# A change to a kernel

A Trainium2 kernel in raw Bass. Each change is traced through the code before it is run; then its result is given, and at the end why.

## The inputs

From the reference program:

~~~python
D_MODEL = 1024
BATCH = 1
SEQ = 512
DEPTH = 4
N_MIXERS = 3
N_A = (DEPTH + 2) // 3
N_B = (DEPTH + 1) // 3
N_C = DEPTH // 3
D_RNN = 1280
A_HEADS = 16
A_HEAD_DIM = D_RNN // A_HEADS
A_CONV = 4
LRU_C = 8.0
D_SGU = D_MODEL
SGU_CHUNK = 128
SGU_GROUPS = 8
SGU_GROUP_DIM = D_SGU // SGU_GROUPS
D_CONV = D_MODEL
C_CONV = 3
D_FF = 4 * D_MODEL
EPS = 1e-6
DEPTH_2 = 1
HEAD_DIM = 64
RWKV_HEADS = 16
RWKV_DIM = RWKV_HEADS * HEAD_DIM
DECAY_LORA = 64
AAA_LORA = 64
GATE_LORA = 160
GN_EPS = HEAD_DIM * 1e-5
RWKV_IN = 3 * RWKV_DIM + DECAY_LORA + AAA_LORA + GATE_LORA
DIL_GROUPS = ((128, 1), (512, 4), (2048, 16))
HEADS_PER_GROUP = 4
ATTN_HEADS = 3 * HEADS_PER_GROUP
ATTN_DIM = ATTN_HEADS * HEAD_DIM
ATTN_OUT_DIM = HEADS_PER_GROUP * HEAD_DIM
IN_SPLITS = (RWKV_DIM, RWKV_DIM, RWKV_DIM, DECAY_LORA, AAA_LORA, GATE_LORA,
             ATTN_DIM, ATTN_DIM, ATTN_DIM, D_MODEL, D_MODEL)
N_IN = RWKV_IN + 3 * ATTN_DIM + 2 * D_MODEL
MEM_LEN = 256
XATTN_HEADS = 4
def setup_inputs(seed=0):
    out = dict(first_inputs(seed))
    for name, value in second_inputs(seed + 1).items():
        if name != "x":
            out[name + "_2"] = value
    return out
def setup_inputs(seed=0):
    import zlib
    import numpy as np
    out = dict(_drawn_inputs(seed))
    spreads = {}
    factors = {'a_gate_a_b': 3.317,
     'norm_mix_g_2': 4.253,
     'a0_2': 4.094,
     'gn_w_2': 8.0,
     'gn_b_2': 8.0,
     'norm_x_g_2': 8.0,
     'norm_mem_g_2': 8.0,
     'norm_ffn_g_2': 11.236,
     'norm_final_g_2': 7.452}
    for name, (base, spread) in spreads.items():
        noise = np.random.default_rng([zlib.crc32(name.encode()), seed]).standard_normal(out[name].shape)
        drawn = base * np.exp(spread * noise) if base else spread * noise
        out[name] = __import__('jax').numpy.asarray(drawn.astype(out[name].dtype))
    for name, factor in factors.items():
        out[name] = (out[name] * factor).astype(out[name].dtype)
    return out
~~~

## The kernel

This version passes the check below. Parts that the changes do not touch are left out, as marked.

~~~python
import math
from contextlib import ExitStack
import concourse.bass as bass
from concourse import mybir
ALU = mybir.AluOpType
ACT = mybir.ActivationFunctionType
AX = mybir.AxisListType
F32 = mybir.dt.float32
F32R = mybir.dt.float32r
P = 128
T = 512
D = 1024
ND = D // P
FF = 4 * D
DRNN = 1280
NR = DRNN // P
HDA = 80
# ... lines 18 to 20 left out
CH = 64
# ... lines 22 to 26 left out
BAND = [(i, o) for o in range(5) for i in range(o * P // HDA * HDA // P, -(-(-(-(o + 1) * P // HDA) * HDA) // P))]
class Stage:
    def __init__(self, name, w, groups, upg, kb, col, row0=0, rhs="x", kind="plain", period=None, swap=False,
                 n=T, only1=False, hook=False):
        self.name, self.w, self.groups, self.upg, self.kb, self.col, self.row0 = name, w, groups, upg, kb, col, row0
        self.rhs, self.kind, self.period, self.swap, self.n, self.only1, self.hook = rhs, kind, period, swap, n, only1, hook
class At:
    def __init__(self, st, i, c, half):
        self.j, self.st, self.c, self.i, self.half_i = i + c, st, c, i, half
    def unit(self, s):
        return self.i * self.st.upg + (self.st.u0 + self.c * self.st.upg + s)
# ... lines 38 to 41 left out
    def group(self):
        return self.i + (self.st.g0 + self.c)
    def pair(self):
        return (self.st.g0 + self.c) % 2
# ... lines 46 to 60 left out
def build(nc, a, out):
# ... lines 62 to 82 left out
    ident = pers("ident", [P, P])
    ones = pers("ones", [P, P])
    headones = pers("headones", [P, P])
    rs = pers("rs", [P, T])
    acc = pers("acc", [P, T])
    tmp = pers("tmp", [P, 2, T + 8])
    hf = pers("hf", [P, 2, T])
    sq = hf
    sd = hf
    prm = [pers(f"prm{i}", [P, P]) for i in range(4)]
    small = pers("small", [P, 64])
# ... lines 94 to 99 left out
    def at(name, kib, shape, dt=F32, base_at=None):
        n = 4
        for s in shape[1:]:
            n *= s
        off = (ARENA if base_at is None else base_at) + int(kib * KIB)
        assert base_at is not None or off + n <= LIMIT, (name, off + n, LIMIT)
        return nc.alloc_sbuf_tensor_at(name, shape, dt, offset=off)
    hh = at("hh", 0, [P, 16, T], F32R)
    hl = at("hl", 32, [P, 16, T], F32R)
    yh = at("yh", 40, [P, NR, T], F32R)
    yl = at("yl", 60, [P, NR, T], F32R)
    xtok = at("xtok", 0, [P, 4, D])
    rows = at("rows", 16, [P, 4, P])
    acc1 = at("acc1", 92, [P, T])
    ga = at("ga", 0, [P, NR, T])
    xc = at("xc", 20, [P, NR, T])
    ra = at("ra", 40, [P, NR, T])
    ig = at("ig", 60, [P, NR, T])
# ... lines 118 to 129 stand in the diff
    qT = at("qT", 0, [P, 6, T])
    kT = at("kT", 12, [P, 6, T])
    vt = at("vt", 24, [P, 4, 768])
    dist = at("dist", 36, [P, 9, P])
    sc = at("sc", 41, [P, 3, 768])
    pt = at("pt", 50, [P, 2, 6, P])
    I32 = mybir.dt.int32
# ... lines 137 to 186 left out
    ps = [ctx.enter_context(nc.psum_tensor(f"ps{i}", [P, T], F32)) for i in range(8)]
# ... lines 188 to 195 left out
    units = sem("units_multiplied")
    evac = sem("tiles_evacuated")
    acted = sem("tiles_acted")
    pooled = sem("pool_done")
    squared = sem("squares_ready")
    split = sem("operands_split")
    ssum = sem("square_sums")
    rooted = sem("roots_ready")
    chain = sem("vector_chain")
    S = {}
    def s(name):
        if name not in S:
            S[name] = sem(name)
        return S[name]
    stages = {}
    order = []
    count = dict(u=0, g=0, a=0, q=0, t=0, n=0)
    def stage(name, *args, **kw):
        st = Stage(name, *args, **kw)
        st.u0, st.g0, st.a0, st.q0, st.t0, st.n0 = (count[k] for k in "ugaqtn")
        st.norm = (count["q"], count["n"] - 1)
        back = {"x": ND, "h": 16, "y": 5 * st.upg if st.upg == 2 else ND, "m": None, "g": None}[st.rhs]
        st.need0 = count["t"] - back if (st.hook or st.rhs in "hy") and back else None
# ... lines 219 to 225 stand in the diff
        count["u"] += st.groups * st.upg
        count["g"] += st.groups
        count["a"] += {"relu": tiles, "fin": tiles, "gelu": tiles, "gelusq": tiles, "sigm": tiles, "spill": tiles, "y": tiles}.get(st.kind, 0) + kw.get("extra_a", 0)
        count["q"] += {"relu": tiles, "fin": tiles + 1, "last": tiles + 1, "gelusq": tiles + 1}.get(st.kind, 0)
        count["t"] += {"relu": tiles, "fin": tiles}.get(st.kind, 0)
        count["n"] += {"fin": 1, "last": 1, "gelusq": 1}.get(st.kind, 0)
        if st.nosplit:
            st.kind = "fin"
        stages[name] = st
        order.append(st)
        return st
    def tiles_split(name, n):
        stages[name] = (count["t"], count["a"])
        count["t"] += n
        count["a"] += n
    lin = lambda c0: (lambda j: j * 256 + c0)
    def norm_from_pool(name):
        stages[name] = (count["q"], count["n"], count["a"], count["t"])
# ... lines 244 to 248 left out
    G_MIX, G_MLP, G_FIN, G_B, G_MIX2, G_X, G_MEM, G_FFN, G_FIN2 = 0, 32, 64, 72, 80, 88, 96, 104, 112
    G_MID, G_SQ = 120, 100
    gain = lambda c: (0, c)
    def mlp(name, w1, w2, g):
        for h in range(2):
            stage(f"{name}_up{h}", w1, 8, 1, 8, lin(h * 2048), kind="relu", hook=h == 0)
            stage(f"{name}_down{h}", w2, 4, 2, 8, lin(0), row0=h * 16, rhs="h", kind="fin" if h else "resid")
            stages[f"{name}_down{h}"].gain = g
    for l in range(4):
        kind, j = l % 3, l // 3
        if kind == 0:
            w = a["a_w_in"][j]
            stage(f"l{l}_branch", w, 5, 1, 8, lin(DRNN), kind="conv4", hook=True)
            stage(f"l{l}_gate", w, 5, 1, 8, lin(0), kind="agate")
# ... lines 263 to 271 stand in the diff
            tiles_split(f"l{l}_mix", ND)
            stage(f"l{l}_out", a["c_w_out"][0], 4, 1, 8, lin(0), rhs="y", kind="fin")
        stages[f"l{l}_out"].gain = G_MLP + 8 * l
        mlp(f"l{l}_mlp", a["mlp_w1"][l], a["mlp_w2"][l], G_MIX + 8 * (l + 1) if l < 3 else None)
        if l == 3:
            stages["l3_mlp_down1"].gain = G_MID
    w2nd = a["w_in_2"][0]
    Q0 = 3 * D + 288
    stage("q", w2nd, 3, 1, 8, lin(Q0), kind="scale", hook=True)
    stage("k", w2nd, 3, 1, 8, lin(Q0 + 768), kind="scale")
    stage("v", w2nd, 3, 1, 8, lin(Q0 + 1536), kind="tok", swap=True)
    stage("memk", a["xa_wkv_2"][0], 4, 1, 8, lin(0), rhs="m", kind="memk", n=MEM)
    stage("memv", a["xa_wkv_2"][0], 4, 1, 8, lin(D), rhs="m", kind="memv", swap=True)
    stage("gates", w2nd, 6, 1, 8, lin(Q0 + 2304), kind="spill").first = 0
# ... lines 286 to 310 left out
    def sp_stage(sp, st):
        def body(p, first):
            for su in range(st.upg):
                w, r, kb, c = weights(st, p.j, su)
# ... lines 315 to 318 left out
                sp.wait_ge(lower, p.unit(su) + 1)
# ... lines 320 to 323 left out
                sp.dma_start(raw[:, p.slot(su), 0:kb], src).then_inc(landed[p.slot(su)], 16)
        run_groups(sp, st, body)
    def act_split(act, p, su):
        act.wait_ge(landed[p.slot(su)], p.turn(su) * 16 + 16)
        act.wait_ge(units, p.unit(su) + 1)
# ... lines 329 to 332 left out
        nc.scalar.activation(wh[:, p.slot(su), 0:n], raw[:, p.slot(su), 0:n], ACT.Copy).then_inc(upper, 1)
    def dve_split(dve, p, su):
        dve.wait_ge(upper, p.unit(su) + 1)
        n = rows_of(p.unit(su))
        nc.vector.tensor_tensor(wl[:, p.slot(su), 0:n], raw[:, p.slot(su), 0:n], wh[:, p.slot(su), 0:n],
                                ALU.subtract).then_inc(lower, 1)
# ... lines 339 to 343 left out
    def pe_stage(pe, st):
        operands = srcs[st.rhs]
        need = (lambda k: st.need0 + k + 1) if st.need0 is not None else None
        def body(p, first):
            banks = [ps[2 * p.pair()], ps[2 * p.pair() + 1]]
            ops = operands
            pe.wait_ge(evac, p.group() * 2 + 2)
            for su in range(st.upg):
                slot = p.slot(su)
                kb = st.kb if st.kind != "merge" else (2, 8)[p.c // 4]
                pe.wait_ge(lower, p.unit(su) + 3)
                k0 = su * kb
                terms = ((wh, 0), (wh, 1), (wl, 0))
                if st.swap:
                    nt = 4 if st.rhs == "x" else 2
                    for tt in range(nt):
                        bank = banks[tt // (nt // 2)]
                        o = bank[:, tt % (nt // 2) * 256:tt % (nt // 2) * 256 + 256]
                        for k in range(kb):
                            if need and tt == 0 and p.c == 0:
                                pe.wait_ge(split, need(k))
# ... lines 365 to 367 left out
                    last.then_inc(units, 1)
                    continue
                mts = (1,) if st.kind == "lora" and p.c == 1 else (0, 1)
                for k in range(kb):
# ... lines 372 to 379 left out
                    if st.kind == "g2":
                        pe.wait_ge(s("side_split"), k + 1)
                        at_ = slice(96 * k, P)
                    if need and (p.c < 1 or st.kind == "merge" and p.c == 4) and not (st.kind == "merge" and p.c < 4):
                        pe.wait_ge(split, need(kk))
# ... lines 385 to 387 left out
                        pe_pairs_within(pe, p.c)
                    if st.name == "gates2" and k == 4:
                        pe_pairs_within(pe, 12 + p.c)
                    for mt in mts:
                        for n_, (wt, oi) in enumerate(terms):
                            last = nc.tensor.matmul(banks[mt][:, 0:st.n], wt[at_, slot, k, mt * P:mt * P + P],
                                                    ops[oi][at_, kk, 0:st.n],
# ... lines 395 to 400 stand in the diff
                    pe.wait_ge(s("mid_summed"), ND)
                    nc.tensor.matmul(ps[5][:], ones[:], acc1[:], start=True, stop=True).then_inc(s("mid_sums"), 1)
            if st.kind == "rkv":
# ... lines 404 to 409 stand in the diff
        pe.wait_ge(pooled, n[0])
        nc.tensor.matmul(ps[4][:], ones[:], acc[:], start=True, stop=True).then_inc(ssum, 1)
    def act_norm(act, n, eps=0):
        act.wait_ge(ssum, n[1] + 1)
        nc.scalar.activation(sd[:, 0], ps[4][:], ACT.Sqrt, scale=1.0 / D, bias=small[:, eps:eps + 1]).then_inc(rooted, 1)
    def dve_norm(dve, n):
        dve.wait_ge(rooted, n[1] + 1)
        link(nc.vector.reciprocal(rs[:], sd[:, 0]))
# ... lines 418 to 422 left out
    def col(k, c):
        return prm[k][:, c:c + 1]
# ... lines 425 to 429 left out
        return prm[0][:, bass.ds(t + st.gain, 1)]
    def act_stage(act, st, dest=None, fn=None, custom=None):
        def body(p, first):
            split_next(act_split, act, p, st)
            if first and st.name == "q":
                act_norm(act, st.norm, 2)
# ... lines 436 to 441 stand in the diff
            for mt in range(2):
                t = p.j * 2 + mt
                if custom or st.kind in ("scale", "resid", "conv4", "tok", "memk", "memv", "g2"):
                    continue
                act.wait_ge(evac, p.group() * 2 + 5 + mt)
                if st.kind in ("fin", "gelusq"):
                    act.wait_ge(pooled, p.i * 2 + (st.q0 + 2 * p.c + mt))
                act.wait_ge(evac, 1)
                if st.kind == "relu":
                    nc.scalar.activation(hh[:, bass.ds(t, 1)], tmp[:, mt:mt + 1, 0:T], ACT.Square).then_inc(acted, 1)
                elif st.kind == "fin":
                    if st.classes:
                        if t >= 2:
                            act.wait_ge(s("mid_summed"), t - 1)
                        nc.scalar.activation(in_classes(xh[:, t]), by4(x[:, t]), ACT.Copy, scale=col(0, G_MID + t)).then_inc(acted, 1)
                        nc.scalar.activation(in_classes(tmp[:, mt, 0:T]), by4(x[:, t]), ACT.Square)
                        nc.scalar.activation(in_classes(sq[:, mt]), by4(x[:, t]), ACT.Square, scale=col(1, G_SQ + t)).then_inc(squared, 1)
                        continue
                    if not st.nosplit:
                        nc.scalar.activation(xh[:, bass.ds(t, 1)], x[:, bass.ds(t, 1)], ACT.Copy,
                                             scale=gaincol(st, t)).then_inc(acted, 1)
                    nc.scalar.activation(sq[:, mt:mt + 1], x[:, bass.ds(t, 1)], ACT.Square).then_inc(squared, 1)
                elif st.kind == "gelusq":
                    nc.scalar.activation(dest[:, bass.ds(t, 1)], tmp[:, mt:mt + 1, 0:T], fn).then_inc(acted, 1)
                    act.wait_ge(acted, p.i * 2 + (st.a0 + 2 * p.c + mt + 3))
                    nc.scalar.activation(sq[:, mt:mt + 1], dest[:, bass.ds(t, 1)], ACT.Square).then_inc(squared, 1)
                elif st.kind in ("gelu", "sigm"):
                    nc.scalar.activation(dest[:, bass.ds(t, 1)], tmp[:, mt:mt + 1, 0:T], fn).then_inc(acted, 1)
        run_groups(act, st, body)
    def pool_stage(pool, st):
        if st.kind not in ("relu", "fin", "gelusq"):
            return
        if st.kind in ("fin", "gelusq"):
            pool_norm_start(pool, st.n0)
        def body(p, first):
            for mt in range(2):
                if st.kind == "relu":
                    pool.wait_ge(evac, p.group() * 2 + 5 + mt)
                    nc.gpsimd.tensor_tensor(hf[:, mt], tmp[:, mt, 0:T], tmp[:, mt, 0:T], ALU.mult).then_inc(pooled, 1)
                else:
                    pool.wait_ge(squared, p.i * 2 + (st.s0 + 2 * p.c + mt + 1))
                    pool.wait_ge(pooled, p.i * 2 + (st.q0 + 2 * p.c + mt + 1))
                    if st.classes:
                        t = p.j * 2 + mt
                        nc.gpsimd.tensor_tensor(acc[:], acc[:], sq[:, mt], ALU.add).then_inc(pooled, 1)
                        if t:
                            pool.wait_ge(s("mid_summed"), t)
                            nc.gpsimd.tensor_tensor(acc1[:], acc1[:], tmp[:, mt, 0:T], ALU.add).then_inc(s("mid_summed"), 1)
                        else:
                            nc.gpsimd.tensor_copy(acc1[:], tmp[:, mt, 0:T]).then_inc(s("mid_summed"), 1)
                        continue
                    nc.gpsimd.tensor_tensor(acc[:], acc[:], sq[:, mt], ALU.add).then_inc(pooled, 1)
        run_groups(pool, st, body)
    def pool_norm_start(pool, n):
        if n:
            pool.wait_ge(ssum, n)
        nc.gpsimd.memset(acc[:], 0.0).then_inc(pooled, 1)
# ... lines 499 to 504 stand in the diff
                    dve.wait_ge(s("mid_root"), 1)
                    nc.vector.reciprocal(acc1[:], acc1[:]).then_inc(s("mid_vector"), 1)
            if early:
                early(p)
            dve.wait_ge(units, p.unit(st.upg - 1) + 3)
            b = 2 * p.pair()
            t0 = p.j * 2
            if custom:
                custom(p, b)
            elif st.kind == "relu":
                for mt in range(2):
                    nc.vector.scalar_tensor_tensor(out=tmp[:, mt, 0:T], in0=ps[b + mt][:], scalar=0.0, in1=rs[:],
                                                   op0=ALU.max, op1=ALU.mult).then_inc(evac, 1)
                for mt in range(2):
                    dve.wait_ge(acted, p.i * 2 + (st.a0 + 2 * p.c + mt + 3))
                    dve.wait_ge(pooled, p.i * 2 + (st.q0 + 2 * p.c + mt + 1))
                    t = t0 + mt
                    nc.vector.tensor_tensor(hl[:, bass.ds(t, 1)], hf[:, mt:mt + 1], hh[:, bass.ds(t, 1)],
                                            ALU.subtract).then_inc(split, 1)
            elif st.kind in ("resid", "fin"):
                for mt in range(2):
                    xt = x[:, bass.ds(t0 + mt, 1)]
                    nc.vector.tensor_tensor(xt, xt, ps[b + mt][:].rearrange("p (a n) -> p a n", a=1),
                                            ALU.add).then_inc(evac, 1)
                if st.kind == "fin" and not st.nosplit:
                    for mt in range(2):
                        t = t0 + mt
                        dve.wait_ge(acted, p.i * 2 + (st.a0 + 2 * p.c + mt + 3))
                        if st.classes:
                            nc.vector.scalar_tensor_tensor(out=in_classes(xl[:, t]), in0=by4(x[:, t]), scalar=col(0, G_MID + t),
                                                           in1=in_classes(xh[:, t]), op0=ALU.mult, op1=ALU.subtract).then_inc(split, 1)
                            continue
                        nc.vector.scalar_tensor_tensor(out=xl[:, bass.ds(t, 1)], in0=x[:, bass.ds(t, 1)],
                                                       scalar=gaincol(st, t), in1=xh[:, bass.ds(t, 1)],
                                                       op0=ALU.mult, op1=ALU.subtract).then_inc(split, 1)
            elif st.kind in ("gelu", "sigm", "gelusq", "spill"):
                for mt in range(2):
                    dve.wait_ge(acted, p.i * 2 + (st.a0 + 2 * p.c + mt + 1))
                    nc.vector.tensor_tensor(tmp[:, mt, 0:T], ps[b + mt][:], rs[:], ALU.mult).then_inc(evac, 1)
            elif st.kind == "scale":
                for mt in range(2):
                    nc.vector.tensor_tensor(dest[:, bass.ds(t0 + mt, 1)],
                                            ps[b + mt][:].rearrange("p (a n) -> p a n", a=1),
                                            rs[:].rearrange("p (a n) -> p a n", a=1), ALU.mult).then_inc(evac, 1)
# ... lines 549 to 576 left out
    def pool_init(pool):
        pool.sem_inc(lower, 2)
        pool.sem_inc(units, 2)
        pool.sem_inc(evac, 4)
# ... lines 581 to 618 left out
    def act_resplit(act, norm, g, first):
        q0, n, a0, _ = norm
# ... lines 621 to 645 left out
    def act_init(act):
# ... lines 647 to 651 left out
        nc.scalar.activation(small[:, 24:44], small[:, 4:24], ACT.Exp, scale=-1.0).then_inc(s("lambda_exp"), 1)
    def dve_softplus(dve):
# ... lines 654 to 672 left out
        nc.vector.tensor_copy(small[:, 4:5], q[:, 0:1]).then_inc(s("lambda_abs"), 1)
# ... lines 674 to 683 left out
    def act_upper(act, name, t, f, src=None, to=None):
        act.wait_ge(s(name + "_y"), src if src is not None else t + 1)
        nc.scalar.activation((yh if to is None else to)[:, t], f, ACT.Copy).then_inc(acted, 1)
    def dve_lower_y(dve, name, t, f):
        dve.wait_ge(acted, stages[name][1] + t + 3)
        nc.vector.tensor_tensor(yl[:, t], f, yh[:, t], ALU.subtract).then_inc(split, 1)
    def done(l):
        return NR * (l // 3)
    def pool_a(pool, l):
        n = f"l{l}"
        for grp in range(2):
            for o in range(5):
                if grp:
                    pool.wait_ge(s("a_band"), done(l) + o + 1)
                mine = [b for b, (_, oo) in enumerate(BAND) if oo == o]
                bs = slice(mine[0], mine[-1] + 1)
                pool.dma_start(gw[:, bs], a["gate_band"][l // 3, grp, :, bs]).then_inc(s(f"gates_landed{o}"), 16)
        for t in range(NR):
            pool.wait_ge(s("a_gates"), 2 * done(l) + 2 * t + 2)
            nc.gpsimd.tensor_tensor(ig[:, t], ig[:, t], xc[:, t], ALU.mult).then_inc(s("a_gated"), 1)
    def dve_conv4(l):
        n, j = f"l{l}", l // 3
        def custom(p, b):
# ... lines 707 to 709 left out
            for mt in range(2):
                t = 2 * p.j + mt
                w = lambda k: col(1, CONVW + (j * 4 + k) * NR + t)
                nc.vector.tensor_tensor(xpad[:, mt, 3:3 + T], ps[b + mt][:], rs[:], ALU.mult).then_inc(evac, 1)
                nc.vector.wait_ge(evac, p.group() * 2 + 5 + mt)
                link(nc.vector.tensor_scalar(xc[:, t], xpad[:, mt, 3:3 + T], w(3), col(1, CONVB + j * NR + t), ALU.mult, ALU.add))
                for k in (2, 1):
                    link(nc.vector.scalar_tensor_tensor(out=xc[:, t], in0=xpad[:, mt, k:k + T], scalar=w(k), in1=xc[:, t],
                                                        op0=ALU.mult, op1=ALU.add))
                nc.vector.scalar_tensor_tensor(out=xc[:, t], in0=xpad[:, mt, 0:T], scalar=w(0), in1=xc[:, t],
                                               op0=ALU.mult, op1=ALU.add).then_inc(s("a_xc"), 1)
                nc.vector.wait_ge(s("a_xc"), done(l) + t + 1)
        return custom
    def pe_a(pe, l):
        n = f"l{l}"
        for t in range(NR):
            grp, o = t // 5, t % 5
            pe.wait_ge(s(f"gates_landed{o}"), 16 * (2 * (l // 3) + grp + 1))
# ... lines 728 to 747 stand in the diff
        for t0 in range(0, NR, 2):
            for t in (t0, t0 + 1):
                act.wait_ge(s("a_band"), done(l) + t + 1)
                b = 4 + 2 * (t % 2)
                nc.scalar.activation(ra[:, t], ps[b][:], ACT.Sigmoid, bias=col(2, GAB + j * NR + t)).then_inc(s("a_gates"), 1)
                nc.scalar.activation(ig[:, t], ps[b + 1][:], ACT.Sigmoid, bias=col(2, GXB + j * NR + t)).then_inc(s("a_gates"), 1)
            if t0 == 0:
                act.wait_ge(s("lambda_abs"), 2)
            for t in (t0, t0 + 1):
                act.wait_ge(s("a_gates"), 2 * done(l) + 2 * t + 2)
                k = j * NR + t
                alink(nc.scalar.activation(th[:, t], ra[:, t], ACT.Tanh, scale=c8[:, 1, k:k + 1]))
                nc.scalar.activation(ra[:, t], ra[:, t], ACT.Exp, scale=c8[:, 0, k:k + 1]).then_inc(s("a_exp"), 1)
        for t in range(NR):
            act.wait_ge(s("a_var"), done(l) + t + 1)
            nc.scalar.activation(th[:, t], th[:, t], ACT.Sqrt).then_inc(s("a_root"), 1)
    def dve_a(dve, l):
        n = f"l{l}"
        for t in range(NR):
            dve.wait_ge(s("a_exp"), done(l) + t + 1)
            link(nc.vector.tensor_tensor(tmp[:, t % 2, 0:T], ra[:, t], ra[:, t], ALU.mult))
            nc.vector.scalar_tensor_tensor(out=th[:, t], in0=tmp[:, t % 2, 0:T], scalar=1.0, in1=th[:, t],
                                           op0=ALU.add, op1=ALU.mult).then_inc(s("a_var"), 1)
        for t in range(NR):
            dve.wait_ge(s("a_root"), done(l) + t + 1)
            dve.wait_ge(s("a_gated"), done(l) + t + 1)
            nc.vector.tensor_tensor(ig[:, t], th[:, t], ig[:, t], ALU.mult).then_inc(s("a_u"), 1)
    def act_gate(l):
        n = f"l{l}"
        def custom(p):
            for mt in range(2):
                t = 2 * p.j + mt
                nc.scalar.wait_ge(evac, p.group() * 2 + 5 + mt)
                nc.scalar.activation(ga[:, t], tmp[:, mt, 0:T], ACT.Gelu_apprx_tanh).then_inc(s("a_gelu"), 1)
# ... lines 782 to 788 left out
    def dve_gate(l):
        n = f"l{l}"
        def outputs(ts):
            for t in ts:
                nc.vector.wait_ge(s("a_gelu"), done(l) + t + 1)
                nc.vector.wait_ge(s("a_h"), done(l) + t + 1)
                nc.vector.tensor_tensor(ga[:, t], xc[:, t], ga[:, t], ALU.mult).then_inc(s("a_y"), 1)
# ... lines 796 to 798 left out
        def custom(p, b):
            j = p.j
            for mt in range(2):
                if j:
                    nc.vector.wait_ge(s("a_gelu"), done(l) + 2 * j - 1 + mt)
                nc.vector.tensor_tensor(tmp[:, mt, 0:T], ps[b + mt][:], rs[:], ALU.mult).then_inc(evac, 1)
            if j:
                outputs((2 * j - 2, 2 * j - 1))
            for t in (2 * j, 2 * j + 1):
                nc.vector.wait_ge(s("a_u"), done(l) + t + 1)
                nc.vector.tensor_tensor_scan(xc[:, t], ra[:, t], ig[:, t], 0.0, ALU.mult, ALU.add).then_inc(s("a_h"), 1)
            if j:
                lowers((2 * j - 2, 2 * j - 1))
            if j == 4:
                outputs((8, 9))
                lowers((8, 9))
# ... lines 815 to 876 stand in the diff
            for mt in range(2):
                link(nc.vector.memset(pc[:, mt, 0:2], 0.0))
        for mt in range(2):
            t = t0 + mt
            w = lambda k: col(2, CCONV + k * 8 + t)
            if which == 0:
                nc.vector.tensor_tensor(gcs[:, mt], ps[b + mt][:], rs[:], ALU.mult).then_inc(evac, 1)
            elif which == 1:
                nc.vector.tensor_tensor(tmp[:, mt, 0:T], ps[b + mt][:], rs[:], ALU.mult).then_inc(evac, 1)
                nc.vector.wait_ge(evac, p.group() * 2 + 5 + mt)
                link(nc.vector.tensor_tensor(pc[:, mt, 2:2 + T], tmp[:, mt, 0:T], gcs[:, mt], ALU.mult))
# ... lines 888 to 891 left out
            else:
                nc.vector.tensor_tensor(tmp[:, mt, 0:T], ps[b + mt][:], rs[:], ALU.mult).then_inc(evac, 1)
                nc.vector.wait_ge(evac, p.group() * 2 + 5 + mt)
                nc.vector.tensor_tensor(cv[:, mt], cv[:, mt], tmp[:, mt, 0:T], ALU.mult).then_inc(s("l2_y"), 1)
# ... lines 896 to 909 left out
        for n_, delta in enumerate(range(3, -4, -1)):
# ... lines 911 to 926 left out
    def dve_tok(p, b):
        for tt in range(4):
            ins = nc.vector.tensor_scalar(vt[:, tt, p.j * 256:p.j * 256 + 256], ps[b + tt // 2][:, tt % 2 * 256:tt % 2 * 256 + 256],
                                          rscol[:, tt:tt + 1], None, ALU.mult)
            if tt % 2:
                ins.then_inc(evac, 1)
        dve_attn_scores(nc.vector, after_group(G["v"], p.c))
    def pe_rscol(pe):
        pe.wait_ge(evac, stages["q"].g0 * 2 + 6)
        pe.wait_ge(s("mid_root"), 1)
        for tt in range(4):
# ... lines 938 to 1019 left out
    def act_attn_slot(act, k):
        if 0 <= k < NCOMBO:
            r = k % 3
            act.wait_ge(s("at_max"), k + 1)
            act.activation(sc[:, r], sc[:, r], ACT.Exp, scale=0.125,
                           bias=stat[:, 3 + r:4 + r], accum_out=den[:, r:r + 1]).then_inc(s("at_exp"), 1)
# ... lines 1026 to 1034 left out
    def dve_before(st):
        def early(p):
# ... lines 1037 to 1049 left out
        for mt in range(2):
# ... lines 1051 to 1062 left out
        for mt in range(2):
# ... lines 1064 to 1082 left out
        for mt in range(2):
# ... lines 1084 to 1110 left out
        for mt, m, d in zip(mts, mu, dests):
# ... lines 1112 to 1114 left out
        for mt in mts:
            nc.vector.tensor_tensor(by4(tmp[:, mt, 1:T + 1]), in_classes(ps[b + mt][:]), in_classes(rs[:]), ALU.mult).then_inc(evac, 1)
    def shift_end(n0, mts, mu, dests, done):
        for e, (mt, m, d) in enumerate(zip(mts, mu, dests)):
# ... lines 1119 to 1155 left out
        which, jj = c % 3, c // 3
# ... lines 1157 to 1214 left out
        act.activation(t5, t2, ACT.Exp, scale=-LOG_DECAY).then_inc(s("pair_exp"), 1)
        act.wait_ge(s("pair_exp"), 2 * q + 1)
        act.activation(t2, t2, ACT.Exp, scale=LOG_DECAY).then_inc(s("pair_exp"), 1)
# ... lines 1218 to 1307 left out
        which, jj = p.j % 3, p.j // 3
# ... lines 1309 to 1313 left out
        for mt in range(2):
# ... lines 1315 to 1321 left out
        for mt in range(2):
# ... lines 1323 to 1325 left out
    X, Z, Yt, W0, U, ST = (ck[n_] for n_ in ("X", "Z", "Yt", "W0", "U", "ST"))
# ... lines 1327 to 1480 left out
    def b3(bank, n_=CH):
# ... lines 1482 to 1515 left out
    def dve_chunks(dve):
# ... lines 1517 to 1520 left out
        pair = mk[:, 0:2].unsqueeze(1).to_broadcast([P, 4, 2, CH])
# ... lines 1522 to 1598 left out
        for mt in range(2):
# ... lines 1600 to 1614 left out
    def act_merge(p):
        ts = {2: (0, 1), 3: range(2, ND)}.get(p.j, ())
# ... lines 1617 to 1644 left out
        for n_, t in enumerate(MEM_TILES):
# ... lines 1646 to 1656 left out
        for n_, t in enumerate(MEM_TILES):
# ... lines 1658 to 1662 left out
        n_ = p.j + (4 if p.st.name == "memv" else 0)
        if n_ >= 2:
            nc.vector.wait_ge(s(f"kv_stored{n_ % 2}"), 16 * (n_ // 2))
        for mt in range(2):
# ... lines 1667 to 1669 left out
        for n_ in range(8):
# ... lines 1671 to 1707 left out
    def act_cross(act):
        for n in range(17):
            if n < 16:
                act.wait_ge(s("cx_max"), n + 1)
                act.activation(sx[:, n % 4], ps[4 + n % 2][:, 0:MEM], ACT.Exp, scale=1.0 / 16, bias=stx[:, 4 + n % 4:5 + n % 4],
                               accum_out=stx[:, 8 + n % 4:9 + n % 4]).then_inc(s("cx_exp"), 1)
# ... lines 1714 to 1810 left out
    def dve_second(dve):
        nc.vector.memset(small[:, 45:46], 0.0).then_inc(s("mid_vector"), 1)
# ... lines 1813 to 1854 left out
    def act_final(act):
        act_norm(act, final_norm)
        for n_ in range(8):
            act.wait_ge(s("late_turned"), 16 + n_ + 1)
            nc.scalar.activation(xtok[:, n_ // 2, n_ % 2 * T:n_ % 2 * T + T], ps[4 + n_ % 4][:], ACT.Copy).then_inc(s("late_copied"), 1)
# ... lines 1860 to 1866 left out
    G = stages
    def pool_mlp(pool, n):
        for h in range(2):
            pool_stage(pool, G[f"{n}_up{h}"])
            pool_stage(pool, G[f"{n}_down{h}"])
    @block.sync
    def _(sp):
        sp_init(sp)
        for st in order:
            sp_stage(sp, st)
            if st.name == "l1_v":
                sp_b(sp)
            sp_extra(sp, st.name)
        sp_final(sp)
    @block.gpsimd
    def _(pool):
        pool_init(pool)
        for l in range(4):
# ... lines 1885 to 1891 stand in the diff
        pool_second(pool)
    @block.tensor
    def _(pe):
        pe_init(pe)
        for l in range(4):
            if l % 3 == 0:
                pe_stage(pe, G[f"l{l}_branch"])
                pe_a(pe, l)
                pe_stage(pe, G[f"l{l}_gate"])
# ... lines 1901 to 1907 stand in the diff
            for h in range(2):
                pe_stage(pe, G[f"l{l}_mlp_up{h}"])
                pe_stage(pe, G[f"l{l}_mlp_down{h}"])
        pe_second(pe)
        pe_final(pe)
    @block.scalar
    def _(act):
        act_split(act, At(order[0], 0, 0, 0), 0)
        act_init(act)
        for l in range(4):
            if l % 3 == 0:
                act_stage(act, G[f"l{l}_branch"])
# ... lines 1920 to 1928 stand in the diff
            for h in range(2):
                act_stage(act, G[f"l{l}_mlp_up{h}"])
                act_stage(act, G[f"l{l}_mlp_down{h}"])
        act_second(act)
        act_final(act)
    @block.vector
    def _(dve):
        dve_split(dve, At(order[0], 0, 0, 0), 0)
        dve_init(dve)
        dve_softplus(dve)
        for l in range(4):
            if l % 3 == 0:
                dve_stage(dve, G[f"l{l}_branch"], custom=dve_conv4(l))
# ... lines 1942 to 1950 stand in the diff
            for h in range(2):
                dve_stage(dve, G[f"l{l}_mlp_up{h}"])
                dve_stage(dve, G[f"l{l}_mlp_down{h}"])
        dve_second(dve)
        dve_final(dve)
    ctx.close()
_INS = [
    "x", "norm_mix_g", "norm_mlp_g", "final_norm_g", "a_w_in", "a_conv_w", "a_conv_b", "gate_band", "a_gate_a_b",
    "a_gate_x_b", "a_lambda", "a_w_out", "b_w_in", "b_norm_g", "b_w_s", "b_s_bias", "b_w_out",
# ... lines 1960 to 1964 left out
def pack_gates(inputs):
# ... lines 1966 to 1968 left out
    full = np.zeros((2, layers, 2, n, n), w.dtype)
# ... lines 1970 to 1990 left out
~~~

## The check

Each version is built for the chip and then run in the instruction-level simulator with its race detector on. The run must end, and the outputs must be finite and agree with the reference within bounds. A version can fail by a data race, a semaphore race, a deadlock, NaN or inf, wrong values, a read of memory that it has not written, or a refusal by the build. The simulator fills memory that was never written with NaN and refuses most reads of bytes that still belong to an earlier tile.

## Change 1, to the kernel above

~~~diff
--- before.py
+++ after.py
@@ -118,12 +118,13 @@
     gw = at("gw", 80, [P, len(BAND), 2, P])
     th = ga
     xpad = at("xpad", 72, [P, 2, T + 8])
-    vv = at("vv", 0, [P, ND, T])
+    mixed_v = at("mixed_v", 0, [P, ND, T])
     uu = at("uu", 16, [P, ND, T])
     wsT = at("wsT", 32, [P, 8, P])
     wsr = at("wsr", 36, [P, 8, P])
-    vtok = at("vtok", 80, [P, 2, 4, P])
-    sbrow = at("sbrow", 84, [1, 8 * P])
+    vtok = at("vtok", 76, [P, 4, D])
+    sbias = at("sbias", 56, [P, 8, P])
+    brs, bsq, bsum, brv = small[:, 4:8], small[:, 8:24], small[:, 24:28], small[:, 28:32]
     gcs = at("gcs", 0, [P, 2, T])
     pc = at("pc", 4, [P, 2, T + 8])
     cv = at("cv", 9, [P, 2, T])
@@ -219,7 +220,7 @@
         st.s0 = 8 * count["n"]
         st.nosplit = name == "ffn_down1"
         st.classes = name == "l3_mlp_down1"
-        st.loop = st.kind in ("relu", "resid", "fin", "gelu", "sigm", "scale", "gelusq") and not st.classes and st.kb != 5
+        st.loop = st.kind in ("relu", "resid", "fin", "scale") and not st.classes and st.kb != 5
         tiles = 2 * st.groups
         if st.nosplit:
             st.kind = "last"
@@ -263,9 +264,10 @@
             tiles_split(f"l{l}_mix", NR)
             stage(f"l{l}_out", a["a_w_out"][j], 4, 2, 5, lin(0), rhs="y", kind="fin")
         elif kind == 1:
-            stage(f"l{l}_v", a["b_w_in"][0], 4, 1, 8, lin(D), kind="gelusq", hook=True)
+            stage(f"l{l}_v", a["b_w_in"][0], 4, 1, 8, lin(D), kind="vtok", swap=True, hook=True)
             stage(f"l{l}_u", a["b_w_in"][0], 4, 1, 8, lin(0), kind="gelu")
-            tiles_split(f"l{l}_mix", ND)
+            stages[f"l{l}_mix"] = (count["t"], count["a"])
+            count["t"] += ND
             stage(f"l{l}_out", a["b_w_out"][0], 4, 1, 8, lin(0), rhs="y", kind="fin")
         else:
             stage(f"l{l}_in", a["c_w_in"][0], 12, 1, 8, lambda j: [1, 2, 0][j % 3] * D + j // 3 * 256, kind="conv3", hook=True)
@@ -395,6 +397,8 @@
                                                     start=k == 0 and su == 0 and n_ == 0,
                                                     stop=k == kb - 1 and su == st.upg - 1 and n_ == 2)
                 last.then_inc(units, 1)
+            if first and st.kind == "vtok":
+                pe_b_columns(pe, st.norm)
             if first:
                 pe_norm(pe, st.norm)
                 if st.name == "q":
@@ -404,6 +408,8 @@
                 pe_pairs(pe, p.c)
             if st.name == "gates2":
                 pe_pairs(pe, 12 + p.c)
+            if st.name == "l1_u":
+                pe_b(pe, p.c)
             pe_attn_slot(pe, after_group(st, p.c))
         run_groups(pe, st, body)
     def pe_norm(pe, n):
@@ -436,6 +442,8 @@
                 act.wait_ge(s("mid_sums"), 1)
                 nc.scalar.activation(acc1[:], ps[5][:], ACT.Sqrt, scale=1.0 / D, bias=small[:, 0:1]).then_inc(s("mid_root"), 1)
             elif first:
+                if st.kind == "vtok":
+                    act_b_columns(act)
                 act_norm(act, st.norm)
             if custom:
                 custom(p)
@@ -499,6 +507,8 @@
     def dve_stage(dve, st, dest=None, custom=None, early=None):
         def body(p, first):
             split_next(dve_split, dve, p, st)
+            if first and st.kind == "vtok":
+                dve_b_columns(dve)
             if first:
                 dve_norm(dve, st.norm)
                 if st.name == "q":
@@ -728,20 +738,11 @@
             pe.wait_ge(s("a_xc"), done(l) + 5 * grp + 5)
             if t >= 2:
                 pe.wait_ge(s("a_gates"), 2 * done(l) + 2 * (t - 1))
-            full, low, high = ([(b, i) for b, (i, oo) in enumerate(BAND) if oo == o and i - o == e] for e in (0, 1, -1))
-            LO, HI, ALL = slice(0, 64), slice(64, P), slice(0, P)
-            first = [(rows_, b, i, g) for g in range(2) for rows_, part in ((LO, low), (HI, high))[g:g + 1] for b, i in part]
-            last_ = [(rows_, b, i, g) for g in range(2) for rows_, part in ((HI, high), (LO, low))[g:g + 1] for b, i in part]
-            middle = [(ALL, b, i, g) for g in range(2) for b, i in full]
-            seq = first + middle + last_
-            for m, (rows_, b, i, g) in enumerate(seq):
-                mine = [n_ for n_, e in enumerate(seq) if e[3] == g]
-                if m == len(first) + len(middle):
-                    pe.wait_ge(s("a_halves"), done(l) + t + 1)
-                last = nc.tensor.matmul(ps[4 + 2 * (t % 2) + g][:], gw[rows_, b, g], xc[rows_, 5 * grp + i],
-                                        start=m == mine[0], stop=m == mine[-1])
-                if m == len(first) - 1:
-                    last.then_inc(s("a_halves"), 1)
+            mine = [(b, i) for b, (i, oo) in enumerate(BAND) if oo == o]
+            for g in range(2):
+                for m, (b, i) in enumerate(mine):
+                    last = nc.tensor.matmul(ps[4 + 2 * (t % 2) + g][:], gw[:, b, g], xc[:, 5 * grp + i],
+                                            start=m == 0, stop=m == len(mine) - 1)
             last.then_inc(s("a_band"), 1)
     def act_a(act, l):
         n, j = f"l{l}", l // 3
@@ -815,62 +816,108 @@
         return custom
     def sp_b(sp):
         sp.dma_start(wsr[:], a["b_w_s"][0].rearrange("g t s -> t g s")).then_inc(s("ws_landed"), 16)
-        sp.dma_start(sbrow[:], a["b_s_bias"][0].rearrange("(a g) t -> a (g t)", a=1)).then_inc(s("sb_landed"), 16)
+        sp.dma_start(sbias[:], a["b_s_bias"][0].rearrange("g t -> (g t)").partition_broadcast(P)
+                     .rearrange("p (g t) -> p g t", g=8)).then_inc(s("sb_landed"), 16)
     def pool_b(pool):
         pool.wait_ge(s("ws_landed"), 16)
         nc.gpsimd.affine_select(out=wsr[:], in_=wsr[:], compare_op=ALU.is_ge, fill=0.0, base=0,
                                 pattern=[[0, 8], [-1, P]], channel_multiplier=1).then_inc(s("ws_masked"), 1)
-    def pe_b(pe, norm):
-        pe.wait_ge(s("ws_masked"), 1)
-        for g in range(8):
-            last = nc.tensor.transpose(ps[5 + g // 4][:, g % 4 * P:g % 4 * P + P], wsr[:, g], ident[:])
-        last.then_inc(s("ws_turned"), 1)
-        pe_norm(pe, norm)
-        pe.wait_ge(s("sb_landed"), 16)
-        pe.wait_ge(s("wsT_ready"), 2)
-        for g in range(8):
-            pe.wait_ge(s("v_normed"), g + 1)
-            if g >= 2:
-                pe.wait_ge(s("vtok_ready"), g - 1)
-            for c in range(4):
-                last = nc.tensor.transpose(ps[4 + g % 2][:, c * P:c * P + P], vv[:, g, c * P:c * P + P], ident[:])
-            last.then_inc(s("v_turned"), 1)
-            pe.wait_ge(s("vtok_ready"), g + 1)
-            if g >= 2:
-                pe.wait_ge(s("l1_y"), g - 1)
-            for c in range(4):
-                o = ps[6 + g % 2][:, c * P:c * P + P]
-                nc.tensor.matmul(o, ones[0:1, :], sbrow[0:1, g * P:g * P + P], start=True, stop=False)
-                last = nc.tensor.matmul(o, vtok[:, g % 2, c], wsT[:, g], start=False, stop=True)
-            last.then_inc(s("mixed"), 1)
-    def act_b(act, norm):
-        act_norm(act, norm)
-        for g in range(8):
-            act.wait_ge(s("v_turned"), g + 1)
-            if g >= 2:
-                act.wait_ge(s("mixed"), g - 1)
-            nc.scalar.activation(vtok[:, g % 2], ps[4 + g % 2][:].rearrange("p (c n) -> p c n", c=4), ACT.Copy)\
-                .then_inc(s("vtok_ready"), 1)
-            if g:
-                act_upper(act, "l1", g - 1, uu[:, g - 1])
-        act_upper(act, "l1", 7, uu[:, 7])
-    def dve_b(dve, norm):
-        dve.wait_ge(s("ws_turned"), 1)
-        for h in range(2):
-            nc.vector.tensor_copy(wsT[:, 4 * h:4 * h + 4], ps[5 + h][:].rearrange("p (c n) -> p c n", c=4))\
-                .then_inc(s("wsT_ready"), 1)
-        dve_norm(dve, norm)
-        dve.wait_ge(acted, stages["l1_u"].a0 + 10)
-        for g in range(8):
-            nc.vector.scalar_tensor_tensor(out=vv[:, g], in0=vv[:, g], scalar=col(0, G_B + g), in1=rs[:],
-                                           op0=ALU.mult, op1=ALU.mult).then_inc(s("v_normed"), 1)
-        for g in range(9):
-            if g < 8:
-                dve.wait_ge(s("mixed"), g + 1)
-                nc.vector.tensor_tensor(uu[:, g], uu[:, g], ps[6 + g % 2][:], ALU.mult).then_inc(s("l1_y"), 1)
-            if g:
-                dve.wait_ge(s("l1_y"), g)
-                dve_lower_y(dve, "l1_mix", g - 1, uu[:, g - 1])
+    def pe_b_columns(pe, norm):
+        pe.wait_ge(pooled, norm[0])
+        for tt in range(4):
+            last = nc.tensor.matmul(ps[5][:, tt:tt + 1], acc[:, tt * P:tt * P + P], ones[:, 0:1], start=True, stop=True)
+        last.then_inc(s("b_turned"), 1)
+    def act_b_columns(act):
+        act.wait_ge(s("b_turned"), 1)
+        act.activation(brs, ps[5][:, 0:4], ACT.Sqrt, scale=1.0 / D, bias=small[:, 0:1]).then_inc(s("b_roots"), 1)
+    def dve_b_columns(dve):
+        dve.wait_ge(s("b_roots"), 1)
+        nc.vector.reciprocal(brs, brs).then_inc(s("b_columns"), 1)
+    def act_v(p):
+        act, j = nc.scalar, p.c
+        act.wait_ge(units, p.unit(0) + 3)
+        act.wait_ge(s("b_columns"), 1)
+        b = 2 * p.pair()
+        for tt in range(4):
+            act.activation(vtok[:, tt, j * 256:j * 256 + 256], ps[b + tt // 2][:, tt % 2 * 256:tt % 2 * 256 + 256],
+                           ACT.Gelu_apprx_tanh, scale=brs[:, tt:tt + 1]).then_inc(s("v_tokens"), 1)
+        for tt in range(4):
+            act.wait_ge(s("v_tokens"), 8 * j + 4 + tt)
+            act.activation(sq[:, tt // 2, tt % 2 * 256:tt % 2 * 256 + 256], vtok[:, tt, j * 256:j * 256 + 256], ACT.Square,
+                           accum_out=bsq[:, 4 * tt + j:4 * tt + j + 1]).then_inc(s("v_tokens"), 1)
+    def dve_v(p, b):
+        nc.vector.wait_ge(s("v_tokens"), 8 * p.c + 4)
+        for mt in range(2):
+            nc.vector.memset(small[:, 44 + mt:45 + mt], 0.0).then_inc(evac, 1)
+    def dve_v_norm(dve):
+        dve.wait_ge(s("v_tokens"), 32)
+        nc.vector.tensor_reduce(bsum, bsq.rearrange("p (t j) -> p t j", j=4), AX.X, ALU.add).then_inc(s("b_columns"), 1)
+        dve.wait_ge(s("b_roots"), 2)
+        nc.vector.reciprocal(brv, bsum).then_inc(s("b_columns"), 1)
+    def act_v_norm(act):
+        act.wait_ge(s("b_columns"), 2)
+        act.activation(bsum, bsum, ACT.Sqrt, scale=1.0 / D, bias=small[:, 0:1]).then_inc(s("b_roots"), 1)
+        act.wait_ge(s("b_columns"), 3)
+        for tt in range(4):
+            act.activation(vtok[:, tt], vtok[:, tt], ACT.Copy, scale=brv[:, tt:tt + 1]).then_inc(s("v_tokens"), 1)
+    def pe_b(pe, c):
+        if c == 0:
+            pe.wait_ge(s("ws_masked"), 1)
+            for g in range(8):
+                last = nc.tensor.transpose(ps[5 + g // 4][:, g % 4 * P:g % 4 * P + P], wsr[:, g], ident[:])
+            last.then_inc(s("b_turned"), 1)
+        if c in (1, 2):
+            pe.wait_ge(s("v_tokens"), 36)
+            pe.wait_ge(s("wsT_ready"), 2)
+            for g in range(4 * c - 4, 4 * c):
+                if c == 2:
+                    pe.wait_ge(s("mixed_out"), g - 3)
+                for tt in range(4):
+                    last = nc.tensor.matmul(ps[4 + g % 4][:, tt * P:tt * P + P], vtok[:, tt, g * P:g * P + P], wsT[:, g],
+                                            start=True, stop=True)
+                last.then_inc(s("mixed"), 1)
+    def act_u(p):
+        act = nc.scalar
+        for mt in range(2):
+            act.wait_ge(evac, p.group() * 2 + 5 + mt)
+            act.activation(uu[:, 2 * p.c + mt], tmp[:, mt, 0:T], ACT.Gelu_apprx_tanh).then_inc(acted, 1)
+        for t in {2: range(4), 3: range(4, ND)}.get(p.c, ()):
+            act.wait_ge(s("l1_y"), t + 1)
+            act.activation(yh[:, t], uu[:, t], ACT.Copy).then_inc(s("l1_upper"), 1)
+    def dve_mixed(dve, gs):
+        dve.wait_ge(s("sb_landed"), 16)
+        for g in gs:
+            dve.wait_ge(s("mixed"), g + 1)
+            nc.vector.scalar_tensor_tensor(out=mixed_v[:, g].rearrange("p (c n) -> p c n", c=4),
+                                           in0=ps[4 + g % 4][:].rearrange("p (c n) -> p c n", c=4), scalar=col(0, G_B + g),
+                                           in1=sbias[:, g].unsqueeze(1).to_broadcast([P, 4, P]),
+                                           op0=ALU.mult, op1=ALU.add).then_inc(s("mixed_out"), 1)
+    def dve_product(dve, ts):
+        for t in ts:
+            dve.wait_ge(acted, stages["l1_u"].a0 + t + 3)
+            dve.wait_ge(s("mixed_out"), t + 1)
+            nc.vector.tensor_tensor(uu[:, t], uu[:, t], mixed_v[:, t], ALU.mult).then_inc(s("l1_y"), 1)
+    def dve_lower_l1(dve, ts):
+        for t in ts:
+            dve.wait_ge(s("l1_upper"), t + 1)
+            nc.vector.tensor_tensor(yl[:, t], uu[:, t], yh[:, t], ALU.subtract).then_inc(split, 1)
+    def dve_u(p):
+        dve = nc.vector
+        if p.c == 1:
+            dve.wait_ge(s("b_turned"), 2)
+            for h in range(2):
+                dve.tensor_copy(wsT[:, 4 * h:4 * h + 4], ps[5 + h][:].rearrange("p (c n) -> p c n", c=4))\
+                    .then_inc(s("wsT_ready"), 1)
+        elif p.c == 2:
+            dve_mixed(dve, range(4))
+            dve_product(dve, range(4))
+        elif p.c == 3:
+            dve_mixed(dve, range(4, 8))
+            dve_lower_l1(dve, range(4))
+            dve_product(dve, (4, 5))
+    def dve_b(dve):
+        dve_product(dve, (6, 7))
+        dve_lower_l1(dve, range(4, ND))
     def dve_conv3(p, b):
         which, t0 = p.j % 3, p.j // 3 * 2
         if p.j == 0:
@@ -1885,7 +1932,6 @@
             if l % 3 == 0:
                 pool_a(pool, l)
             if l == 1:
-                pool_stage(pool, G["l1_v"])
                 pool_b(pool)
             pool_stage(pool, G[f"l{l}_out"])
             pool_mlp(pool, f"l{l}_mlp")
@@ -1901,7 +1947,6 @@
             elif l == 1:
                 pe_stage(pe, G["l1_v"])
                 pe_stage(pe, G["l1_u"])
-                pe_b(pe, G["l1_u"].norm)
             else:
                 pe_stage(pe, G["l2_in"])
             pe_stage(pe, G[f"l{l}_out"])
@@ -1920,9 +1965,9 @@
                 act_a(act, l)
                 act_stage(act, G[f"l{l}_gate"], custom=act_gate(l))
             elif l == 1:
-                act_stage(act, G["l1_v"], vv, ACT.Gelu_apprx_tanh)
-                act_stage(act, G["l1_u"], uu, ACT.Gelu_apprx_tanh)
-                act_b(act, G["l1_u"].norm)
+                act_stage(act, G["l1_v"], custom=act_v)
+                act_v_norm(act)
+                act_stage(act, G["l1_u"], custom=act_u)
             else:
                 act_stage(act, G["l2_in"], custom=act_conv3)
             act_stage(act, G[f"l{l}_out"])
@@ -1942,9 +1987,10 @@
                 dve_a(dve, l)
                 dve_stage(dve, G[f"l{l}_gate"], custom=dve_gate(l))
             elif l == 1:
-                dve_stage(dve, G["l1_v"])
-                dve_stage(dve, G["l1_u"])
-                dve_b(dve, G["l1_u"].norm)
+                dve_stage(dve, G["l1_v"], custom=dve_v)
+                dve_v_norm(dve)
+                dve_stage(dve, G["l1_u"], early=dve_u)
+                dve_b(dve)
             else:
                 dve_stage(dve, G["l2_in"], custom=dve_conv3)
             dve_stage(dve, G[f"l{l}_out"])
~~~

### Trace

1. The hunks, in order.
- Arena: `mixed_v` at 0, `vtok` [P,4,D] at 76, `sbias` at 56; `brs`, `bsq`, `bsum`, `brv` are views of `small[:, 4:32]`.
- `st.loop` drops gelu, sigm and gelusq.
- `l1_v` becomes kind "vtok", `swap=True`; `l1_mix` adds to `t` only.
- `pe_stage` adds `pe_b_columns` before `pe_norm`, and `pe_b(pe, p.c)` in `l1_u`.
- `act_stage` adds `act_b_columns` before `act_norm`; `dve_stage` adds `dve_b_columns` before `dve_norm`.
- `pe_a` uses whole 128-row bands and drops `a_halves`.
- Layer 1 is rewritten: ps[4..7], semaphores `b_turned`, `b_roots`, `b_columns`, `v_tokens`, `mixed`, `mixed_out`, `l1_y`, `l1_upper`.
- The Pool stage of `l1_v` goes; the call sites follow.

2. Arena. `vtok` is 4*1024*4 B = 16 KiB, so 76..92, ending where `acc1` starts. Layer 1 uses 8 tiles of 2 KiB in `yl` (60..76) and in `yh` (40..56), so `vtok` and `sbias` (56..60) clear both. `mixed_v` 0..16, `uu` 16..32, `wsT` 32..36 and `wsr` 36..40 abut. `sbias` lies where the MLP's `hl` (32..64) was. SP issues the last `l1_v` load, unit 3, after `lower >= unit + 1`. With `lower` started at 2, that means unit 1 was split, and the split waits `units >= unit + 1`, also started at 2, so the last down1 unit was multiplied. The bias DMA comes after that and is ordered.

3. `small[:, 4:32]`. Does `c8`, read again in layer 3, live there? Its definition is left out. `dve_softplus` uses `small[:, 4:5]` as the destination of a signalling copy, and columns 4:44 hold the lambda inputs and their exponentials. The printed lines show no later reader, so nothing can be held against it.

4. Counters. The old gelusq added 8 to `a`, 9 to `q`, 1 to `n`; "vtok" adds none, and the Pool stage with its memset and eight adds is gone. `l1_out` therefore has matching `q0`, `s0` and `n0`. Pool's memset of `acc` waits for `ssum`, raised by `pe_norm` after `pe_b_columns` on the same queue; the Trainium skill's TensorE page says matmuls complete in program order, so `acc` is read before it is cleared. `l1_upper` replaces `acted` for `yh`, matching the removed count of 8.

5. Band gates. Full rows multiply halves the old code skipped. `xc` is covered by `a_xc >= done(l) + 5*grp + 5`. Whether the skipped halves of `gate_band` are zero rests on `pack_gates`, left out; by band geometry they would be.

6. Column sums. `acc[:, tt*P:...]` as stationary with `ones[:, 0:1]` gives one token column each, for tt = 0..3, into ps[5] columns 0..3. Each has `start=True`; the PSUM page says this clears bits, not data, and each column is one complete matmul. ACT waits `b_turned` 1, writes `brs`, and raises `b_roots` to 1. DVE waits for it, inverts in place, and raises `b_columns` to 1.

7. `act_v`, group 0. It waits for `units` and `b_columns >= 1`, writes four Gelu blocks (`v_tokens` 1..4), then squares into `sq[:, tt // 2, ...]`. For tt = 0 and 1 these are `sq[:, 0, 0:256]` and `sq[:, 0, 256:512]`. The declarations are `sq = hf` and `sd = hf`. Who else touches `hf[:, 0]` then? `act_norm` writes `sd[:, 0]` just before, and DVE's `dve_norm` reads it:
`dve.wait_ge(rooted, n[1] + 1)` then `link(nc.vector.reciprocal(rs[:], sd[:, 0]))`.
Is that read ordered before the squares?

8. DVE's order in group 0 is split, `dve_b_columns` (`b_columns` = 1), `dve_norm`, then the units wait, then `dve_v`. The only DVE signal `act_v` waits for, `b_columns >= 1`, is raised before the `rs` reciprocal. It cannot cover that later read. `v_tokens` is raised by ACT itself. `units` comes from PE, whose group-0 matmuls need splits made earlier; `ssum` and `b_turned` depend on Pool's `acc`. ACT's `split_next` stands before `act_norm`, hence before the data that the reciprocal reads exists. The `evac` of group 0 is raised in `dve_v`, itself after `v_tokens` 4, and ACT waits for no `evac` in this stage. The removed gelusq path did wait `evac >= group*2 + 5 + mt`, raised after a multiply by `rs`, which closed this. Now ACT's write to `hf[:, 0, 0:512]` and DVE's read of the same 2048 bytes per partition have no order. The engines are independent, so DVE may still be reading, or waiting to start.

9. Middle and last trips of `l1_v`. Group 1 waits `v_tokens` 12 before its first square; group 3 ends at 32. `dve_v_norm` waits 32, reduces, and `b_columns` goes to 2; ACT roots, `b_roots` 2; DVE inverts, `b_columns` 3; four scaled copies bring `v_tokens` to 36. Each semaphore has one incrementing engine. `dve_v` raises `evac` by 2 per group after the four Gelu reads of the banks, so bank reuse is ordered.

10. `l1_u`. At c = 0 PE transposes into ps[5] and ps[6], `b_turned` 2; DVE's early step at c = 1 copies to `wsT`. At c = 1 PE mixes g = 0..3 into ps[4..7]; DVE drains them at c = 2, and PE at c = 2 waits `mixed_out` 1..4 for g = 4..7. ACT at c = 2 waits `l1_y` 1..4, made by the same early step. At c = 3 ACT waits 5..8, the last two from `dve_b`, which needs only tiles 6 and 7 acted before that wait. The chain has no cycle. `sbias` is broadcast to 128 partitions and `G_B` is per feature partition, so the formula agrees.

11. Weighing. Space, counters, bank hand-over and the mixing chain hold on the printed lines. A fault stands on every schedule as a missing order: the group-0 squares over `hf[:, 0]` against DVE's reciprocal of `sd[:, 0]`. It may well leave the values intact, since four Gelu blocks precede the write, but a race detector going by waits would report it, early in layer 1. The forecast is a data race in SBUF; the residual doubt is an order supplied by a left-out line.

Verdict before the run: it fails with a data race (chance of passing: 12 in 100).

### Result

The version failed with a data race.

~~~text
RaceCondition: Single-core race (core 0)
WRITE(hf_61) without proper synchronization with prior op READ(hf_61) which is DVE instruction #338, but this WRITE is only synchronized with DVE instructions through #337.
Prior Instruction I-22914 : DVE Reciprocal wait:S[roots_ready]>=3 out=[dt.float32@rs_58_set:[[512, 128], [1, 512]]] in=[dt.float32@hf_61_set:[[1024, 128], [1, 512]]]  update:S[vector_chain]++1
Current Instruction I-18670 : ACT Activation wait:S[v_tokens]>=4 out=[dt.float32@hf_61_set:[[1024, 128], [1, 256]], dt.float32@small_66_set+8:[[64, 128], [1, 1]]] in=[dt.float32@vtok_88_set:[[4096, 128], [1, 256]], 0, 1, 0] func=ActivationFunctionType.Square  update:S[v_tokens]++1
~~~

## Why change 1 failed

Another version passed the same check. Against the failing version:

~~~diff
--- before.py
+++ after.py
@@ -843,12 +843,12 @@
                            ACT.Gelu_apprx_tanh, scale=brs[:, tt:tt + 1]).then_inc(s("v_tokens"), 1)
         for tt in range(4):
             act.wait_ge(s("v_tokens"), 8 * j + 4 + tt)
-            act.activation(sq[:, tt // 2, tt % 2 * 256:tt % 2 * 256 + 256], vtok[:, tt, j * 256:j * 256 + 256], ACT.Square,
+            act.activation(mixed_v[:, tt, j % 2 * 256:j % 2 * 256 + 256], vtok[:, tt, j * 256:j * 256 + 256], ACT.Square,
                            accum_out=bsq[:, 4 * tt + j:4 * tt + j + 1]).then_inc(s("v_tokens"), 1)
     def dve_v(p, b):
         nc.vector.wait_ge(s("v_tokens"), 8 * p.c + 4)
         for mt in range(2):
-            nc.vector.memset(small[:, 44 + mt:45 + mt], 0.0).then_inc(evac, 1)
+            nc.vector.memset(small[:, 48 + 2 * p.c + mt:49 + 2 * p.c + mt], 0.0).then_inc(evac, 1)
     def dve_v_norm(dve):
         dve.wait_ge(s("v_tokens"), 32)
         nc.vector.tensor_reduce(bsum, bsq.rearrange("p (t j) -> p t j", j=4), AX.X, ALU.add).then_inc(s("b_columns"), 1)
~~~

In `l1_v` group 0, ACT runs `act_norm`, which writes `sd[:, 0]`. DVE then reads it in `reciprocal(rs[:], sd[:, 0])`, DVE #338, waiting `roots_ready>=3`. `act_v` waits for `units`, `b_columns` 1 and its own `v_tokens` 4, then squares into `sq[:, 0, 0:256]`. Since `sq = hf` and `sd = hf`, these are the same bytes.

DVE raises `b_columns` in `dve_b_columns`, before `dve_norm`. ACT is therefore ordered only with DVE through #337, likely the `brs` reciprocal. #338 updates only `vector_chain`, for which `act_v` never waits. `units` also proves nothing about #338, because PE's group-0 matmuls need earlier splits only.

The repair sends the squares to `mixed_v[:, tt, j % 2 * 256:...]`, which the reciprocal does not read. Its first use by DVE, in `dve_mixed`, comes after `dve.wait_ge(s("v_tokens"), 32)`. That cures this pair. The same hunk also gives each group's memsets their own columns, where `small[:, 44 + mt:45 + mt]` was rewritten by every group; whether that pair would be reported is not run.

The deciding rule is in the message and in the Trainium skill's overview page: engines run independently and only semaphores order them. A chip is exposed too, since a late DVE would invert squares into `rs`; the four preceding Gelu blocks make that unlikely but order nothing.

The trace in hindsight. The forecast was right. Step 8 decided it, on the aliasing found in step 7: "It cannot cover that later read" is what the message says with "only synchronized with DVE instructions through #337". Its account of the removed path also holds: `evac` came after the multiply by `rs`. The message settles step 11's doubt about an order in a left-out line: none exists. Step 3 rested on the left-out `c8` definition and step 5 on the left-out body of `pack_gates`; the passing version keeps both parts. Step 9 counted `evac` but did not examine the memsets' repeated destination columns, which the repair also changed.

To carry over. When a change moves an engine's scratch write into a buffer with several names, list the other engine's last read under every alias and check that the wait used is incremented after that read, not by an instruction just before it.
